# First and second RMS norms staged through PSUM, with the V projection started on the un-normalised input and scaled afterwards

A Trainium2 kernel in raw Bass, reviewed for correctness before it was run.

## The reference

~~~python
import jax, jax.numpy as jnp
from jax import lax
import numpy as np
D_MODEL = 1024
BATCH = 1
SEQ = 512
DEPTH = 1
PLE_DIM = 256
ATTN_HEADS = 8
ATTN_HEAD_DIM = 64
ATTN_WIDTH = ATTN_HEADS * ATTN_HEAD_DIM
Q_BLOCK = 128
CONV_WIDTH = ATTN_WIDTH
CONV_K = 3
N_BRANCH = 2
PEER_HEADS = 8
PEER_NKEYS = 128
PEER_N_EXPERTS = PEER_NKEYS * PEER_NKEYS
PEER_QDIM = 256
PEER_HALF = PEER_QDIM // 2
PEER_TOPK = 16
TOKEN_CHUNK = 128
EPS = 1e-6
IN_SIZES = [ATTN_WIDTH, ATTN_WIDTH, ATTN_WIDTH, ATTN_HEADS,
            CONV_WIDTH, CONV_WIDTH, CONV_WIDTH, D_MODEL, D_MODEL]
IN_TOTAL = sum(IN_SIZES)
IN_SPLITS = np.cumsum(IN_SIZES)[:-1].tolist()
kernel_name = "fox_shortconv_peer_hybrid"
def rmsnorm(x, g):
    xf = x.astype(jnp.float32)
    y = xf * lax.rsqrt(jnp.mean(xf * xf, axis=-1, keepdims=True) + EPS) * g.astype(jnp.float32)
    return y.astype(x.dtype)
def forgetting_attention(q, k, v, f_logit):
    B, S, H, Dh = q.shape
    nb = S // Q_BLOCK
    log_f = jax.nn.log_sigmoid(f_logit.astype(jnp.float32))
    c = jnp.cumsum(log_f, axis=1).transpose(0, 2, 1)
    qb = q.reshape(B, nb, Q_BLOCK, H, Dh).transpose(1, 0, 3, 2, 4)
    cqb = c.reshape(B, H, nb, Q_BLOCK).transpose(2, 0, 1, 3)
    kt = k.transpose(0, 2, 1, 3)
    vt = v.transpose(0, 2, 1, 3)
    k_pos = jnp.arange(S)
    scale = ATTN_HEAD_DIM ** -0.5
    def block(args):
        qi, cqi, i = args
        logits = (jnp.einsum('bhqd,bhkd->bhqk', qi, kt).astype(jnp.float32) * scale
                  + cqi[..., :, None] - c[:, :, None, :])
        q_pos = i * Q_BLOCK + jnp.arange(Q_BLOCK)
        mask = k_pos[None, :] <= q_pos[:, None]
        logits = jnp.where(mask, logits, -jnp.inf)
        w = jax.nn.softmax(logits, axis=-1)
        return jnp.einsum('bhqk,bhkd->bhqd', w.astype(vt.dtype), vt)
    out = lax.map(block, (qb, cqb, jnp.arange(nb)))
    return out.transpose(1, 0, 3, 2, 4).reshape(B, S, H * Dh)
def causal_depthwise_conv(z, w):
    C = z.shape[-1]
    return lax.conv_general_dilated(
        z, w[:, None, :].astype(z.dtype), window_strides=(1,),
        padding=[(CONV_K - 1, 0)], dimension_numbers=('NWC', 'WIO', 'NWC'),
        feature_group_count=C)
def peer(h, w_q, k1, k2, u, v):
    B, S, D = h.shape
    q = jnp.einsum('bsd,dhe->bshe', h, w_q)
    s1 = jnp.einsum('bshe,hne->bshn', q[..., :PEER_HALF], k1).astype(jnp.float32)
    s2 = jnp.einsum('bshe,hne->bshn', q[..., PEER_HALF:], k2).astype(jnp.float32)
    v1, i1 = lax.top_k(s1, PEER_TOPK)
    v2, i2 = lax.top_k(s2, PEER_TOPK)
    cand_s = (v1[..., :, None] + v2[..., None, :]).reshape(B, S, PEER_HEADS, PEER_TOPK * PEER_TOPK)
    cand_i = (i1[..., :, None] * PEER_NKEYS + i2[..., None, :]).reshape(B, S, PEER_HEADS, PEER_TOPK * PEER_TOPK)
    top_s, top_j = lax.top_k(cand_s, PEER_TOPK)
    ids = jnp.take_along_axis(cand_i, top_j, axis=-1)
    gates = jax.nn.softmax(top_s, axis=-1)
    T = B * S
    nc = T // TOKEN_CHUNK
    hf = h.reshape(nc, TOKEN_CHUNK, D)
    idf = ids.reshape(nc, TOKEN_CHUNK, PEER_HEADS, PEER_TOPK)
    gf = gates.reshape(nc, TOKEN_CHUNK, PEER_HEADS, PEER_TOPK)
    def chunk(args):
        hc, ic, gc = args
        u_sel = u[ic]
        act = jax.nn.gelu(jnp.einsum('td,thkd->thk', hc, u_sel), approximate=False)
        wgt = gc.astype(hc.dtype) * act
        return jnp.einsum('thk,thkd->td', wgt, v[ic])
    return lax.map(chunk, (hf, idf, gf)).reshape(B, S, D)
def setup_inputs(seed: int = 0) -> dict:
    key = jax.random.key(seed)
    ks = jax.random.split(key, 20)
    D = D_MODEL
    f32 = jnp.float32
    nrm = lambda k, shape, s: jax.random.normal(k, shape, f32) * s
    return {
        "x": nrm(ks[0], (BATCH, SEQ, D), 1.0),
        "p": nrm(ks[1], (DEPTH, BATCH, SEQ, PLE_DIM), 1.0),
        "g_mix": 1.0 + nrm(ks[2], (DEPTH, D), 0.02),
        "w_in": nrm(ks[3], (DEPTH, D, IN_TOTAL), D ** -0.5),
        "b_f": jax.random.uniform(ks[4], (DEPTH, ATTN_HEADS), f32, 1.0, 6.0),
        "conv_w": nrm(ks[5], (DEPTH, CONV_K, CONV_WIDTH), CONV_K ** -0.5),
        "w_branch": nrm(ks[6], (DEPTH, N_BRANCH, ATTN_WIDTH, D), ATTN_WIDTH ** -0.5),
        "w_out": nrm(ks[7], (DEPTH, D, D), D ** -0.5),
        "g_ffn": 1.0 + nrm(ks[8], (DEPTH, D), 0.02),
        "w_peer_q": nrm(ks[9], (DEPTH, D, PEER_HEADS, PEER_QDIM), D ** -0.5),
        "peer_k1": nrm(ks[10], (DEPTH, PEER_HEADS, PEER_NKEYS, PEER_HALF), PEER_HALF ** -0.5),
        "peer_k2": nrm(ks[11], (DEPTH, PEER_HEADS, PEER_NKEYS, PEER_HALF), PEER_HALF ** -0.5),
        "peer_u": nrm(ks[12], (DEPTH, PEER_N_EXPERTS, D), D ** -0.5),
        "peer_v": nrm(ks[13], (DEPTH, PEER_N_EXPERTS, D), PEER_HEADS ** -0.5),
        "g_ple": 1.0 + nrm(ks[14], (DEPTH, D), 0.02),
        "w_ple_gate": nrm(ks[15], (DEPTH, D, D), D ** -0.5),
        "w_ple_proj": nrm(ks[16], (DEPTH, PLE_DIM, D), PLE_DIM ** -0.5),
        "g_final": 1.0 + nrm(ks[17], (D,), 0.02),
    }
def reference(x, p, g_mix, w_in, b_f, conv_w, w_branch, w_out, g_ffn, w_peer_q,
              peer_k1, peer_k2, peer_u, peer_v, g_ple, w_ple_gate, w_ple_proj, g_final):
    B, S, D = x.shape
    for i in range(DEPTH):
        h = rmsnorm(x, g_mix[i])
        proj = h @ w_in[i]
        q, k, v, f_logit, gb, gc_in, xc, g_attn, g_conv = jnp.split(proj, IN_SPLITS, axis=-1)
        attn = forgetting_attention(
            q.reshape(B, S, ATTN_HEADS, ATTN_HEAD_DIM),
            k.reshape(B, S, ATTN_HEADS, ATTN_HEAD_DIM),
            v.reshape(B, S, ATTN_HEADS, ATTN_HEAD_DIM),
            f_logit + b_f[i])
        conv = gb * causal_depthwise_conv(gc_in * xc, conv_w[i])
        branches = jnp.stack([attn, conv], axis=0)
        y_br = jnp.einsum('nbsc,ncd->nbsd', branches, w_branch[i])
        gates = jax.nn.sigmoid(jnp.stack([g_attn, g_conv], axis=0))
        merged = jnp.sum(gates * y_br, axis=0)
        x = x + merged @ w_out[i]
        x = x + peer(rmsnorm(x, g_ffn[i]), w_peer_q[i], peer_k1[i], peer_k2[i], peer_u[i], peer_v[i])
        ple_gate = jax.nn.sigmoid(rmsnorm(x, g_ple[i]) @ w_ple_gate[i])
        x = x + ple_gate * (p[i] @ w_ple_proj[i])
    return rmsnorm(x, g_final)
_drawn_inputs = setup_inputs
def setup_inputs(seed=0):
    import zlib
    import numpy as np
    out = dict(_drawn_inputs(seed))
    spreads = {}
    factors = {'g_ple': 42.925, 'g_final': 8.249}
    for name, (base, spread) in spreads.items():
        noise = np.random.default_rng([zlib.crc32(name.encode()), seed]).standard_normal(out[name].shape)
        drawn = base * np.exp(spread * noise) if base else spread * noise
        out[name] = __import__('jax').numpy.asarray(drawn.astype(out[name].dtype))
    for name, factor in factors.items():
        out[name] = (out[name] * factor).astype(out[name].dtype)
    return out
~~~

## The kernel before

This version passed the check below.

Parts that the change does not touch are left out, as marked.

~~~python
from contextlib import ExitStack
import concourse.bass as bass
from concourse import mybir
F32 = mybir.dt.float32
F32R = mybir.dt.float32r
BF16 = mybir.dt.bfloat16
U32 = mybir.dt.uint32
ALU = mybir.AluOpType
ACT = mybir.ActivationFunctionType
AX = mybir.AxisListType
P = 128
T = 512
TT = T // P
D = 1024
DC = D // P
HEADS = 8
PAIRS = HEADS // 2
HD = 64
CW = 512
CC = CW // P
TAPS = 3
PH = 8
NK = 128
TOPK = 16
HK = PH * TOPK
EPS = 1e-6
MASKED = -3.0e38
UW = 1024
U_V = 0
U_MIX = U_V + 4
N_MIX = 5 * PAIRS
U_MERGE = U_MIX + N_MIX
N_MERGE = 3 * DC
U_OUT = U_MERGE + N_MERGE
U_PQ = U_OUT + DC
N_PQ = 2 * PH
U_DENSE = U_PQ + N_PQ
GB = 8
GROUPS = NK // GB
EARLY = GROUPS - 1
DENSE = T - P
IN_BUFS = 8
IN_LAG = 4
LEAD = 4
LOW_LAG = 1
POOL_U = 5
PACE = 3.95
TAIL_U = 18
LAST = 4
RING = 8
TILE_ORDER = (1, 2, 3, 0)
BATCH = 16
BATCHES = HK // BATCH
ROWS = 8
ROW_LAG = 5
U_V0 = U_DENSE + NK
U_PLE = U_DENSE + 2 * NK
U_GATE = U_PLE + 3
N_UNITS = U_GATE + DC
END_ORDER = (1, 2, 0, 3)
RAW = 4
SL = 8
MIX = ["q", "k"]
for _i in range(PAIRS):
    MIX += ["C", "x"] + (["q", "k"] if _i < PAIRS - 1 else []) + ["B"]
PAIR_CHUNKS = [36, 36, 40, 32]
AHEAD = 6
# ... lines 68 to 73 left out
GT = 32
CH = T // GT
ZERO = 1024
ZEROS = NK * DENSE // ZERO
HEAD_ORDER = [(0, 0), (0, 1), (0, 2), (0, 3), (1, 0), (0, 4), (1, 1), (0, 5), (1, 2), (0, 6)]
# ... lines 79 to 91 left out
EXP_AT = (3, 16, 32, 48)
def peer_block_kernel(nc, xT, pT, stream, w_f, b_f, conv_w, gains, keysT, gate_dram, gelu_dram, outT):
    ctx = ExitStack()
    with ctx:
        def sb(name, shape, dt, where=ctx):
            return where.enter_context(nc.sbuf_tensor(name, shape, dt))
        score_dram = nc.dram_tensor("score_dram", (NK, P, T), F32, kind="Internal").ap()
        gates = nc.dram_tensor("gates", (P, NK, DENSE), F32, kind="Internal").ap()
        def sem(name):
            return ctx.enter_context(nc.semaphore(name))
# ... lines 102 to 151 left out
        rsum = sb("rsum", [P, 3], F32, att)
        att.close()
        mrg = ExitStack()
        merged = sb("merged", [P, DC, T], F32, mrg)
        sig_a = sb("sig_a", [P, 2, T], F32, mrg)
        sig_c = sb("sig_c", [P, 2, T], F32, mrg)
        mrg.close()
        mix.close()
        gout = sb("gout", [P, 4, T], F32)
        sq1 = gout[:, 0:2, :]
        hf1 = gout[:, 2:4, :]
        score_at = sb("score_at", [P, HK], U32)
        row_at = sb("row_at", [P, HK], U32)
        pick_g = sb("pick_g", [P, HK], F32)
        picked = sb("picked", [P, HK], F32)
        pick_w = sb("pick_w", [P, HK], F32)
        ssq2 = sb("ssq2", [P, TT], F32)
        std2 = sb("std2", [P, TT], F32)
        ssq3 = sb("ssq3", [P, 2, TT], F32)
        bias3 = sb("bias3", [P, TT], F32)
        std3 = sb("std3", [P, TT], F32)
        spare = sb("spare", [P, 2 * TT + 1], F32)
        gate_at = sb("gate_at", [P, TT - 1, HK], U32)
        gate_val = sb("gate_val", [P, TT - 1, HK], F32)
        rt = ExitStack()
        zeros = sb("zeros", [P, ZERO], F32, rt)
        rs = ExitStack()
        keys = sb("keys", [P, N_PQ, NK], F32, rs)
        qT = hf1
        scores = sb("scores", [P, 2, TT, NK], F32, rs)
        cand = sb("cand", [P, PH, TOPK, TOPK], F32, rs)
        v12 = sb("v12", [P, TT, N_PQ, TOPK], F32, rs)
        i12 = sb("i12", [P, TT, N_PQ, TOPK], U32, rs)
        i12b = sb("i12b", [P, N_PQ, TOPK], BF16, rs)
        top = sb("top", [P, PH, TOPK], F32, rs)
        topj = sb("topj", [P, PH, TOPK], U32, rs)
        rank = sb("rank", [P, 2, HK], U32, rs)
        rankb = sb("rankb", [P, 2, HK], BF16, rs)
# ... lines 190 to 208 left out
        emb1 = sb("emb1", [P, TT, T], F32, pl)
        squares = sb("squares", [P, D], F32, pl)
        pl.close()
        emb = [gout, emb1]
        normed = [sg[:].rearrange("p a t -> p (a t)"), upd[:].rearrange("p a t -> p (a t)")]
        xt = [sparse_sum[:]] + [x[:, 2 * t:2 * t + 2, :].rearrange("p a t -> p (a t)") for t in range(1, TT)]
        pairs = [ctx.enter_context(nc.psum_tensor(f"pair{b}", [P, D], F32)) for b in range(4)]
        psum = [pairs[b // 2][:, b % 2 * T:(b % 2 + 1) * T] for b in range(8)]
        x_in = [sem(f"x_in{i}") for i in range(4)]
        const_in = sem("const_in")
        keys_in = sem("keys_in")
        raw_in = [sem(f"raw_in{i}") for i in range(RAW)]
        hi_done = sem("hi_done")
        lo_done = sem("lo_done")
        unit_used = sem("unit_used")
        consts = sem("consts")
        consts2 = sem("consts2")
        sq_ready = sem("sq_ready")
        sq_used = sem("sq_used")
        sum_ready = sem("sum_ready")
        std_ready = sem("std_ready")
        diag_ready = sem("diag_ready")
        row_ready = sem("row_ready")
        hf_ready = sem("hf_ready")
        hh_ready = sem("hh_ready")
        h_ready = sem("h_ready")
        v_out = sem("v_out")
        f_ready = sem("f_ready")
        f_out = sem("f_out")
        f_turned = sem("f_turned")
        f_abs = sem("f_abs")
        f_exp = sem("f_exp")
        f_ln = sem("f_ln")
        logf_ready = sem("logf_ready")
        cum_ready = sem("cum_ready")
        cum_out = sem("cum_out")
# ... lines 245 to 323 left out
            else:
                eng.wait_ge(mix_dve, by_dve(m) + 1)
        def wait_low(eng, n):
            if low_by_dve(n):
                eng.wait_ge(low_own, lows_before(n + 1, True))
            else:
                eng.wait_ge(lo_done, lows_before(n + 1, False))
        @block.sync
        def _(sp):
            for i in range(4):
                sp.dma_start(x[:, 2 * i:2 * i + 2, :], xT[2 * i:2 * i + 2].rearrange("c p t -> p c t")).then_inc(x_in[i], 16)
            def load_block(b):
                if b >= IN_BUFS:
                    sp.wait_ge(w_done, b - IN_BUFS + 1)
                elif b == 0:
                    for r in range(TT - 1):
                        sp.wait_ge(scattered[r], 16 * HK)
                sp.wait_ge(score_kept[b % 4], 16 * (b // 4 + 1))
                sp.dma_start(score_in[:, b % IN_BUFS, :], score_dram[b, :, P:]).then_inc(score_back[b % IN_BUFS], 16)
                sp.dma_start(gate[:, b % IN_BUFS, :], gates[:, b, :]).then_inc(gate_in[b % IN_BUFS], 16)
            gates_flat = gates.rearrange("b a t -> b (a t)")
            def clear_gates(i):
                if i == 0:
                    sp.wait_ge(zero_set, 1)
                sp.dma_start(gates_flat[:, ZERO * i:ZERO * (i + 1)], zeros[:]).then_inc(zero_out, 16)
            for n in range(N_UNITS):
                m = n - U_V0
                for i in range(ZEROS):
                    if U_PQ + 9 + i // 2 == n:
                        clear_gates(i)
                if 0 <= m - IN_LAG < NK:
                    load_block(m - IN_LAG)
                if n >= RAW:
                    wait_low(sp, n - RAW)
                if n == U_PLE:
                    sp.dma_start(raw[:, n % RAW, :].rearrange("p (k t) -> p k t", k=2), pT).then_inc(raw_in[n % RAW], 16)
                elif U_PLE < n < U_GATE:
                    sp.dma_start(raw[:, n % RAW, :], stream[U_PLE + 5 * (n - U_PLE - 1)]).then_inc(raw_in[n % RAW], 16)
                elif n >= U_GATE:
# ... lines 363 to 365 left out
                    sp.dma_start(raw[:, n % RAW, :].rearrange("p (j w) -> p j w", j=4),
                                 part.rearrange("j p w -> p j w")).then_inc(raw_in[n % RAW], 16)
                else:
                    sp.dma_start(raw[:, n % RAW, :], stream[n]).then_inc(raw_in[n % RAW], 16)
            for i, tile in enumerate(END_ORDER):
                for half in range(2):
                    k = 2 * i + half
                    sp.wait_ge(out_ready, k + 1)
                    sp.dma_start(outT[4 * half:4 * (half + 1), :, tile * P:(tile + 1) * P].rearrange("c p t -> p c t"),
                                 outb[:, k % 4, :].rearrange("p (c t) -> p c t", c=4)).then_inc(stored[k % 4], 16)
            for i in range(4):
                sp.wait_ge(stored[i], 32)
        @block.gpsimd
        def _(pool):
            nc.gpsimd.memset(mean_w[:], 1.0 / D).then_inc(consts, 1)
            nc.gpsimd.memset(ones[:], 1.0).then_inc(consts, 1)
            nc.gpsimd.memset(eps[:], EPS).then_inc(consts, 1)
            nc.gpsimd.memset(ident[:], 0.0).then_inc(consts, 1)
            nc.gpsimd.memset(tri[:], 1.0).then_inc(consts, 1)
            nc.gpsimd.memset(mask[:], 0.0).then_inc(consts, 1)
            pool.wait_ge(consts, 6)
            nc.gpsimd.affine_select(out=ident[:], in_=ident[:], compare_op=ALU.not_equal, fill=1.0, base=0,
                                    pattern=[[-1, P]], channel_multiplier=1).then_inc(consts2, 1)
# ... lines 389 to 392 left out
            nc.gpsimd.iota(iota_nk[:], pattern=[[1, NK]], base=0, channel_multiplier=0,
                           allow_small_or_imprecise_dtypes=True).then_inc(consts2, 1)
            nc.gpsimd.iota(iota_k[:], pattern=[[1, TOPK]], base=0, channel_multiplier=0,
                           allow_small_or_imprecise_dtypes=True).then_inc(consts2, 1)
            nc.gpsimd.iota(token[:], pattern=[[P, TT]], base=0, channel_multiplier=1,
                           allow_small_or_imprecise_dtypes=True).then_inc(consts2, 1)
            def low(n):
                if low_by_dve(n):
                    return
                pool.wait_ge(hi_done, n + 1)
                nc.gpsimd.tensor_tensor(wl[:, n % SL, :], raw[:, n % RAW, :], wh[:, n % SL, :].bitcast(F32),
                                        ALU.subtract).then_inc(lo_done, 1)
            gate_list = gates.rearrange("b a t -> (b a t)").unsqueeze(1)
            def scatter(i):
# ... lines 407 to 418 left out
            for n in range(U_PQ + SL):
                low(n)
            pool.wait_ge(unit_used, U_PQ)
            nc.gpsimd.memset(zeros[:], 0.0).then_inc(zero_set, 1)
            for n in range(U_PQ + SL, U_DENSE + SL):
# ... lines 424 to 438 left out
            pool.wait_ge(pick_ready, 2)
            pool.wait_ge(unit_used, U_V0)
            for i in range(4):
                pool.wait_ge(score_kept[i], 16 * (NK // 4))
            for step in range(NK):
                if step >= 1:
                    pool.wait_ge(unit_used, U_V0 + step)
                for k in picks_at(step):
                    pick(k)
# ... lines 448 to 450 left out
        def _(pe):
            def three(out, ah, al, bh, bl, start, stop):
                nc.tensor.matmul(out, ah, bh, start=start, stop=False)
                nc.tensor.matmul(out, ah, bl, start=False, stop=False)
                return nc.tensor.matmul(out, al, bh, start=False, stop=stop)
            def w(part, n, c):
                return part[:, n % SL, c * P:(c + 1) * P]
            def project(n, bank, c0=0, c1=DC):
# ... lines 459 to 462 left out
                if c1 == DC:
                    last.then_inc(unit_used, 1)
                return last
            def project_pair(n, bank, chunks_ready, before):
                wait_low(pe, n + 1)
                for c in range(DC):
                    pe.wait_ge(chunks_ready, before + c + 1)
                    for k in range(2):
                        last = three(psum[bank + k][:], w(wh, n + k, c), w(wl, n + k, c), hh[:, c, :], hl[:, c, :],
                                     c == 0, c == DC - 1)
                        if c == DC - 1:
                            last.then_inc(unit_used, 1)
            def norm_sums(k):
                pe.wait_ge(sq_used, DC * (k + 1))
                for tt in range(TT):
                    last = nc.tensor.matmul(psum[6][:, tt:tt + 1], rstd[:, tt * P:(tt + 1) * P], mean_w[:], start=True, stop=True)
                last.then_inc(sum_ready, 1)
                for tt in range(TT):
                    cols = slice(tt * P, (tt + 1) * P)
                    pe.wait_ge(diag_ready, TT * k + tt + 1)
                    last = nc.tensor.matmul(psum[7][:, cols], ones[:], rstd[:, cols], start=True, stop=True)
                last.then_inc(row_ready, 1)
            pe.wait_ge(consts2, 6)
            norm_sums(0)
            pe.wait_ge(wf_split, 1)
            for j in range(4):
                wait_low(pe, U_V + j)
                for c in (2 * j, 2 * j + 1):
                    pe.wait_ge(h_ready, c + 1)
                    for tt in range(TT):
                        cols = slice(tt * P, (tt + 1) * P)
                        wc = slice((c % 2) * CW, (c % 2 + 1) * CW)
                        last = three(psum[tt][:], hh[:, c, cols], hl[:, c, cols], wh[:, U_V + j, wc], wl[:, U_V + j, wc],
                                     c == 0, c == DC - 1)
                last.then_inc(unit_used, 1)
            for c in range(DC):
                last = three(psum[4][0:HEADS, :], wf_h[:, c, :], wf_l[:, c, :], hh[:, c, :], hl[:, c, :], c == 0, c == DC - 1)
            last.then_inc(f_ready, 1)
            pe.wait_ge(v_out, 1)
            project(U_MIX, 0)
            pe.wait_ge(f_out, 1)
            for tt in range(TT):
                last = nc.tensor.transpose(psum[5][:, tt * HEADS:(tt + 1) * HEADS], f_row[:, tt * P:(tt + 1) * P],
                                           ident[0:HEADS, 0:HEADS])
            last.then_inc(f_turned, 1)
            project(U_MIX + 1, 1)
# ... lines 509 to 515 left out
            def transposes(g):
# ... lines 517 to 522 left out
                last.then_inc(pT_ready, 1)
            def values(g):
                pair, e, qi = g // (2 * TT), (g // TT) % 2, g % TT
                pe.wait_ge(pT_out, g + 1)
# ... lines 527 to 534 left out
            for pair in range(PAIRS):
                for s in range(2 * TT):
# ... lines 537 to 548 left out
                    nc.tensor.matmul(psum[3 + g % 2][:, 0:(qi + 1) * P], qa[rows(e), pair % 2, e, qi * P:(qi + 1) * P],
                                     ka[rows(e), pair % 2, e, 0:(qi + 1) * P], start=True, stop=True).then_inc(logits_ready, 1)
                    if g >= 2:
                        transposes(g - 2)
# ... lines 553 to 564 left out
            for dc in range(DC):
# ... lines 566 to 574 left out
                for br, bh, bl in ((1, conv_h, conv_l), (0, attn_h, attn_l)):
                    if dc == 0 and br == 0:
                        pe.wait_ge(pair_out, PAIRS)
                    for c in range(CC):
                        last = three(psum[b + 2 + br][:], w(wh, n + 2, br * CC + c), w(wl, n + 2, br * CC + c),
                                     bh[:, c, :], bl[:, c, :], c == 0, c == CC - 1)
                last.then_inc(unit_used, 1)
            pe.wait_ge(mg_out, DC - 1)
            project_pair(U_OUT, 0, ml_ready, 0)
            for dc in range(2, DC):
                if dc >= 4:
                    pe.wait_ge(wo_out, dc - 3)
                project(U_OUT + dc, dc % 4)
            norm_sums(1)
            def score(n):
                pe.wait_ge(pq_out, n + 1)
                if n == 0:
                    pe.wait_ge(keys_in, 16)
                if n >= 2:
                    pe.wait_ge(sc_out, n - 1)
                for tt in range(TT):
                    last = nc.tensor.matmul(psum[2 + n % 2][:, tt * NK:(tt + 1) * NK], qT[:, n % 2, tt * P:(tt + 1) * P],
                                            keys[:, n, :], start=True, stop=True)
                last.then_inc(sc_ready, 1)
# ... lines 599 to 606 left out
            def score_chunk(u, c, which):
# ... lines 608 to 616 left out
                if c == DC - 1 and which == 2:
                    last.then_inc(unit_used, 1)
            pe.wait_ge(sc_out, N_PQ)
            def turn_x(tile, pair):
# ... lines 621 to 678 left out
            turn2(2)
            def weights(part, n, parts, k, order):
                return part[:, n % SL, :].rearrange(order, j=4, k=parts)[:, k]
            def embedding(half, tile):
# ... lines 683 to 717 left out
            def turn3(i):
                pe.wait_ge(left3, i + 1)
                if i >= 2:
                    pe.wait_ge(out_ready, 2 * (i - 1))
                turn(xt[END_ORDER[i]], i % 2, turned3, 1 if i == TT - 1 else None)
            for half in range(2):
                for i in range(TT):
                    ple_gate(half, i)
                    if half == 1 and i == 2:
                        turn3(0)
                        turn3(1)
            turn3(2)
            turn3(3)
        @block.scalar
        def _(act):
            for dst, src in ((gain, gains), (wf, w_f), (bfb, b_f), (convw, conv_w)):
                act.dma_start(dst[:], src).then_inc(const_in, 16)
            def high(n):
                act.wait_ge(raw_in[n % RAW], 16 * (n // RAW + 1))
                nc.scalar.activation(wh[:, n % SL, :], raw[:, n % RAW, :], ACT.Copy).then_inc(hi_done, 1)
            def next_high(n):
                if n + SL < N_UNITS:
                    act.wait_ge(unit_used, n + 1)
                    high(n + SL)
            def square(k, sqb, c):
                if c >= 2:
                    act.wait_ge(sq_used, DC * k + c - 1)
                nc.scalar.activation(sqb[:, c % 2, :], x[:, c, :], ACT.Square).then_inc(sq_ready, 1)
            def root(k):
                act.wait_ge(sum_ready, k + 1)
                nc.scalar.activation(factor[:], psum[6][:, 0:TT], ACT.Sqrt, bias=eps[:]).then_inc(std_ready, 1)
            def norm(k, hfb, highs=()):
                root(k)
                for c in range(DC):
                    act.wait_ge(hf_ready, DC * k + c + 1)
                    nc.scalar.activation(hh[:, c, :], hfb[:, c % 2, :], ACT.Copy).then_inc(hh_ready, 1)
                    for after, n in highs:
                        if after == c:
                            high(n)
            for c in range(DC):
                act.wait_ge(x_in[c // 2], 16)
                square(0, sq, c)
            high(0)
            norm(0, hf, highs=((0, 1), (2, 2), (4, 3), (6, 4)))
            for n in range(5, SL):
                high(n)
            for n in range(3):
                next_high(U_V + n)
            act.wait_ge(unit_used, U_V + 4)
            for tt in range(TT):
                last = nc.scalar.activation(v_sb[:, tt, :], psum[tt][:], ACT.Copy)
            last.then_inc(v_out, 1)
            next_high(U_V + 3)
            act.wait_ge(f_ready, 1)
            nc.scalar.activation(f_row[:], psum[4][0:HEADS, :], ACT.Copy).then_inc(f_out, 1)
            act.wait_ge(f_abs, 1)
            nc.scalar.activation(fe[:], fa[:], ACT.Exp, scale=-1.0).then_inc(f_exp, 1)
            act.wait_ge(f_exp, 1)
            nc.scalar.activation(fa[:], fe[:], ACT.Ln, bias=ones[:, 0:1]).then_inc(f_ln, 1)
            def gate_rows(pair):
                if pair == 0:
                    act.wait_ge(cum_out, 2)
                if pair >= 2:
                    act.wait_ge(logits_ready, 2 * TT * (pair - 1))
# ... lines 782 to 785 left out
            def mix_out(m):
                act.wait_ge(unit_used, U_MIX + m + 1)
                kind = MIX[m]
                pair = (m + 3) // 5 if kind in "qk" else (m - 2) // 5
                if kind == "C":
                    if pair >= 1:
                        act.wait_ge(mix_dve, 2 * pair - 1)
                    nc.scalar.activation(c_in, psum[m % 3][:], ACT.Copy).then_inc(mix_act, 1)
                    return
                dst = qa if kind == "q" else ka
# ... lines 796 to 810 left out
            def probs_out(g):
# ... lines 812 to 814 left out
                qi = g % TT
                nc.scalar.activation(probsT[:, 0:(qi + 1) * P], psum[5][:, 0:(qi + 1) * P], ACT.Copy).then_inc(pT_out, 1)
            for pair in range(PAIRS):
                for s in range(2 * TT):
# ... lines 819 to 838 left out
            for dc in range(DC):
                b = 4 * (dc % 2)
                for k, buf in enumerate((sig_a, sig_c)):
                    act.wait_ge(unit_used, U_MERGE + 3 * dc + k + 1)
                    if dc >= 2:
                        act.wait_ge(mg_out, dc - 1)
# ... lines 845 to 851 left out
            for c in range(DC):
                if c == 0:
                    act.wait_ge(unit_used, U_OUT - 1)
                elif c == DC - 1:
                    next_high(U_OUT - 1)
                act.wait_ge(mg_out, c + 1)
                nc.scalar.activation(hh[:, c, :], merged[:, c, :], ACT.Copy).then_inc(mh_ready, 1)
            act.dma_start(keys[:], keysT).then_inc(keys_in, 16)
            for c in range(DC):
                act.wait_ge(wo_out, c + 1)
                square(1, sq1, c)
                if c < DC - 1:
                    next_high(U_OUT + c)
            norm(1, hf1)
            next_high(U_OUT + DC - 1)
            def score_out(n):
                act.wait_ge(sc_ready, n + 1)
                if n >= 2:
                    act.wait_ge(sc_used, n - 1)
                nc.scalar.activation(scores[:, n % 2], psum[2 + n % 2][:].rearrange("p (t n) -> p t n", t=TT),
                                     ACT.Copy).then_inc(sc_out, 1)
            for n in range(N_PQ):
                act.wait_ge(unit_used, U_PQ + n + 1)
                if n >= 2:
                    act.wait_ge(sc_ready, n - 1)
                nc.scalar.activation(qT[:, n % 2, :], psum[n % 2][:], ACT.Copy).then_inc(pq_out, 1)
                next_high(U_PQ + n)
                if n >= 1:
                    score_out(n - 1)
            score_out(N_PQ - 1)
            def scores_out(u):
                act.wait_ge(unit_used, U_DENSE + u + 1)
                if u >= 4:
                    act.wait_ge(score_kept[u % 4], 16 * (u // 4))
                nc.scalar.activation(gout[:, u % 4, :], psum[u % 2][:], ACT.Copy).then_inc(early_done, 1)
                next_high(U_DENSE + u)
                act.wait_ge(early_done, u + 1)
                act.dma_start(score_dram[u], gout[:, u % 4, :]).then_inc(score_kept[u % 4], 16)
            def act_bank(b):
                return psum[6 + b % 2 if b < LEAD else b % 2][:, 0:DENSE]
# ... lines 892 to 900 left out
            def high_act(b):
# ... lines 902 to 904 left out
                if b >= RING:
                    act.wait_ge(unit_used, U_V0 + b - RING + 1)
                nc.scalar.activation(act_h[:, b % RING, :], act_bank(b), ACT.Copy).then_inc(wcopy, 1)
            for u in range(NK):
                for r in range(TT):
# ... lines 910 to 913 left out
                if u == NK - TAIL_U + 2:
                    act.wait_ge(x_turned, 1)
                    nc.scalar.activation(sparse_sum[:], pairs[2][:], ACT.Copy).then_inc(sum_copied, 1)
                step = u - NK
                if step >= -LEAD:
# ... lines 919 to 948 left out
            def embeddings(half, tiles):
                for tile in tiles:
                    i = TT * half + tile
                    act.wait_ge(emb_ready, i + 1)
                    nc.scalar.activation(emb[half][:, tile, :], psum[4 + i % 2], ACT.Copy).then_inc(emb_out, 1)
            std_of(0)
            for n in range(U_PLE - SL, U_PLE - LAST):
# ... lines 956 to 973 left out
            def std3_of(i):
                act.wait_ge(squared3, TT + i + 1)
                nc.scalar.activation(std3[:, i:i + 1], ssq3[:, 1, i:i + 1], ACT.Sqrt, bias=bias3[:, i:i + 1],
                                     scale=1.0 / D).then_inc(std3_ready, 1)
            for step in range(2 * TT):
                half, i = divmod(step, TT)
# ... lines 980 to 998 left out
            right = xt[END_ORDER[TT - 1]][:, T:D]
            nc.scalar.activation(right, right, ACT.Copy, scale=std3[:, TT - 1:TT]).then_inc(right3, 1)
        @block.vector
        def _(dve):
            chain = [0]
            def mark(ins):
                chain[0] += 1
                ins.then_inc(dve_own, 1)
            def link(ins):
                mark(ins)
                dve.wait_ge(dve_own, chain[0])
            def add_square(k, sqb, c):
                dve.wait_ge(sq_ready, DC * k + c + 1)
                if c == 0:
                    nc.vector.tensor_copy(rstd[:], sqb[:, 0, :]).then_inc(sq_used, 1)
                else:
                    dve.wait_ge(sq_used, DC * k + c)
                    nc.vector.tensor_tensor(rstd[:], rstd[:], sqb[:, c % 2, :], ALU.add).then_inc(sq_used, 1)
            def norm(k, hfb):
                dve.wait_ge(std_ready, k + 1)
                link(nc.vector.reciprocal(factor[:], factor[:]))
                for tt in range(TT):
                    nc.vector.tensor_scalar(rstd[:, tt * P:(tt + 1) * P], ident[:], factor[:, tt:tt + 1], None,
                                            ALU.mult).then_inc(diag_ready, 1)
                dve.wait_ge(row_ready, k + 1)
                if k == 3:
                    for c in range(DC):
                        nc.vector.scalar_tensor_tensor(out=outb[:, c, :], in0=x[:, c, :], scalar=gain[:, k, c:c + 1],
                                                       in1=psum[7][:], op0=ALU.mult, op1=ALU.mult).then_inc(out_ready, 1)
                    return
                for c in range(DC + 1):
                    if c < DC:
                        if c >= 2:
                            dve.wait_ge(h_ready, DC * k + c - 1)
                        nc.vector.scalar_tensor_tensor(out=hfb[:, c % 2, :], in0=x[:, c, :], scalar=gain[:, k, c:c + 1],
                                                       in1=psum[7][:], op0=ALU.mult, op1=ALU.mult).then_inc(hf_ready, 1)
                    if c >= 1:
                        dve.wait_ge(hf_ready, DC * k + c)
                        dve.wait_ge(hh_ready, DC * k + c)
                        nc.vector.tensor_tensor(hl[:, c - 1, :], hfb[:, (c - 1) % 2, :], hh[:, c - 1, :].bitcast(F32),
                                                ALU.subtract).then_inc(h_ready, 1)
            for c in range(DC):
                if c == 4:
                    dve.wait_ge(const_in, 64)
                    link(nc.vector.tensor_copy(wf_h[:], wf[:]))
                    nc.vector.tensor_tensor(wf_l[:], wf[:], wf_h[:].bitcast(F32), ALU.subtract).then_inc(wf_split, 1)
                add_square(0, sq, c)
            norm(0, hf)
            link(nc.vector.memset(qa[0:HD, :, 1, :], 0.0))
            link(nc.vector.memset(ka[0:HD, :, 1, :], 0.0))
            nc.vector.memset(qa[0:2, :, 1, :], 1.0)
            nc.vector.memset(ka[0:2, :, 1, :], 1.0)
            nc.vector.memset(qa[HD:HD + 2, :, 0, :], 1.0)
            nc.vector.memset(z[:, 0:TAPS - 1], 0.0)
            link(nc.vector.memset(ka[HD:HD + 2, :, 0, :], 1.0))
            nc.vector.memset(nmax[:], 0.0).then_inc(rows_ready, 1)
            dve.wait_ge(f_turned, 1)
# ... lines 1056 to 1060 left out
            dve.wait_ge(f_ln, 1)
            nc.vector.tensor_tensor(logf[:], fz[:], fa[:], ALU.subtract).then_inc(logf_ready, 1)
            dve.wait_ge(cum_ready, 1)
            nc.vector.tensor_copy(cum[:], psum[5][0:HEADS, :]).then_inc(cum_out, 1)
            nc.vector.tensor_scalar(ncum[:], psum[5][0:HEADS, :], -1.0, None, ALU.mult).then_inc(cum_out, 1)
            def mix_out(m):
                kind, pair = MIX[m], (m - 2) // 5
                dve.wait_ge(unit_used, U_MIX + m + 1)
                if kind == "x":
                    dve.wait_ge(mix_act, by_act(m))
                    nc.vector.tensor_tensor(z[:, TAPS - 1:], psum[m % 3][:], c_in, ALU.mult).then_inc(mix_dve, 1)
                    dve.wait_ge(mix_dve, by_dve(m) + 1)
                    link(nc.vector.tensor_scalar(cv, z[:, 2:2 + T], convw[:, 2, pair:pair + 1], None, ALU.mult))
# ... lines 1074 to 1076 left out
                    return
                nc.vector.tensor_tensor(cv, psum[m % 3][:], cv, ALU.mult).then_inc(mix_dve, 1)
                dve.wait_ge(mix_dve, by_dve(m) + 1)
                link(nc.vector.tensor_copy(conv_h[:, pair, :], cv))
                link(nc.vector.tensor_tensor(conv_l[:, pair, :], cv, conv_h[:, pair, :].bitcast(F32), ALU.subtract))
            def pair_done(pair):
# ... lines 1083 to 1085 left out
                nc.vector.tensor_tensor(attn_l[:, pair, :], bank[:], attn_h[:, pair, :].bitcast(F32),
                                        ALU.subtract).then_inc(pair_out, 1)
            for pair in range(PAIRS):
                for s in range(2 * TT):
# ... lines 1090 to 1099 left out
                    nc.vector.tensor_reduce(nmax[:, g % 3:g % 3 + 1], bank[:, 0:(qi + 1) * P], AX.X, ALU.max,
                                            negate=True).then_inc(max_ready, 1)
                    dve.wait_ge(exp_done, g + 1)
                    link(nc.vector.reciprocal(rsum[:, g % 3:g % 3 + 1], rsum[:, g % 3:g % 3 + 1]))
                    row = probs[g % 3][:, 0:(qi + 1) * P]
                    nc.vector.tensor_scalar(row, row, rsum[:, g % 3:g % 3 + 1], None, ALU.mult).then_inc(probs_ready, 1)
                    if pair >= 1 and s == 3:
                        pair_done(pair - 1)
            pair_done(PAIRS - 1)
            def split_merged(c):
                dve.wait_ge(mg_out, c + 1)
                dve.wait_ge(mh_ready, c + 1)
                nc.vector.tensor_tensor(hl[:, c, :], merged[:, c, :], hh[:, c, :].bitcast(F32), ALU.subtract).then_inc(ml_ready, 1)
            for dc in range(DC):
                b = 4 * (dc % 2)
                if dc == DC - 1:
                    for c in range(DC - 1):
                        split_merged(c)
                dve.wait_ge(unit_used, U_MERGE + 3 * dc + 3)
                dve.wait_ge(sig_done, 2 * dc + 2)
                mark(nc.vector.tensor_tensor(sig_a[:, dc % 2, :], psum[b + 2][:], sig_a[:, dc % 2, :], ALU.mult))
                link(nc.vector.tensor_tensor(sig_c[:, dc % 2, :], psum[b + 3][:], sig_c[:, dc % 2, :], ALU.mult))
                nc.vector.tensor_tensor(merged[:, dc, :], sig_a[:, dc % 2, :], sig_c[:, dc % 2, :], ALU.add).then_inc(mg_out, 1)
            split_merged(DC - 1)
            for dc in range(DC):
                dve.wait_ge(unit_used, U_OUT + dc + 1)
                nc.vector.tensor_tensor(x[:, dc, :], psum[dc % 4][:], x[:, dc, :], ALU.add).then_inc(wo_out, 1)
                if dc >= 1:
                    add_square(1, sq1, dc - 1)
            add_square(1, sq1, DC - 1)
            norm(1, hf1)
            def low(n):
                dve.wait_ge(hi_done, n + 1)
                nc.vector.tensor_tensor(wl[:, n % SL, :], raw[:, n % RAW, :], wh[:, n % SL, :].bitcast(F32),
                                        ALU.subtract).then_inc(low_own, 1)
            routed = [0.0]
            low_due = [U_DENSE + POOL_U + SL]
            def beside(us):
                routed[0] += us
                if routed[0] >= PACE:
# ... lines 1140 to 1162 left out
            for r, tt in enumerate(TILE_ORDER):
# ... lines 1164 to 1169 left out
                nc.vector.tensor_tensor(top[:], top[:], gsum[:, 1, :].unsqueeze(2).to_broadcast([P, PH, TOPK]),
                                        ALU.subtract).then_inc(top_ready, 1)
                tj = topj[:].rearrange("p h k -> p (h k)")
                mark(nc.vector.tensor_scalar(rank[:, 0, :], tj, 4, None, ALU.logical_shift_right))
# ... lines 1174 to 1382 left out
def kernel(**inputs):
# ... lines 1384 to 1401 left out
    args = {n: nc.dram_tensor(n, v.shape, mybir.dt.from_np(v.dtype), kind="ExternalInput").ap() for n, v in arrays.items()}
    gate_dram = nc.dram_tensor("gate_dram", (CH, P, NK, GT), F32, kind="Internal").ap()
    gelu_dram = nc.dram_tensor("gelu_dram", (GB * EARLY, P, T), F32, kind="Internal").ap()
    outT = nc.dram_tensor("outT", (DC, P, T), F32, kind="ExternalOutput").ap()
# ... lines 1406 to 1409 left out
~~~

## The change

The V projection no longer waits for the normalised chunks of the first RMS norm. It multiplies the high and low parts of `x * gain` by the weights as soon as chunks arrive, and the per-token factor is applied when V is copied out of PSUM. The squares and normalised chunks of norms 0 and 1 move from SBUF scratch into PSUM banks 4 and 5. The loads of x are interleaved with the first weight units, and the Sqrt table is touched early, so TensorE starts sooner.

~~~diff
--- before.py
+++ after.py
@@ -157,10 +157,8 @@
         sig_c = sb("sig_c", [P, 2, T], F32, mrg)
         mrg.close()
         mix.close()
         gout = sb("gout", [P, 4, T], F32)
-        sq1 = gout[:, 0:2, :]
-        hf1 = gout[:, 2:4, :]
         score_at = sb("score_at", [P, HK], U32)
         row_at = sb("row_at", [P, HK], U32)
         pick_g = sb("pick_g", [P, HK], F32)
         picked = sb("picked", [P, HK], F32)
@@ -176,9 +174,9 @@
         rt = ExitStack()
         zeros = sb("zeros", [P, ZERO], F32, rt)
         rs = ExitStack()
         keys = sb("keys", [P, N_PQ, NK], F32, rs)
-        qT = hf1
+        qT = gout[:, 2:4, :]
         scores = sb("scores", [P, 2, TT, NK], F32, rs)
         cand = sb("cand", [P, PH, TOPK, TOPK], F32, rs)
         v12 = sb("v12", [P, TT, N_PQ, TOPK], F32, rs)
         i12 = sb("i12", [P, TT, N_PQ, TOPK], U32, rs)
@@ -214,8 +212,9 @@
         xt = [sparse_sum[:]] + [x[:, 2 * t:2 * t + 2, :].rearrange("p a t -> p (a t)") for t in range(1, TT)]
         pairs = [ctx.enter_context(nc.psum_tensor(f"pair{b}", [P, D], F32)) for b in range(4)]
         psum = [pairs[b // 2][:, b % 2 * T:(b % 2 + 1) * T] for b in range(8)]
         x_in = [sem(f"x_in{i}") for i in range(4)]
+        gain_in = sem("gain_in")
         const_in = sem("const_in")
         keys_in = sem("keys_in")
         raw_in = [sem(f"raw_in{i}") for i in range(RAW)]
         hi_done = sem("hi_done")
@@ -231,8 +230,10 @@
         row_ready = sem("row_ready")
         hf_ready = sem("hf_ready")
         hh_ready = sem("hh_ready")
         h_ready = sem("h_ready")
+        xh_ready = sem("xh_ready")
+        xl_ready = sem("xl_ready")
         v_out = sem("v_out")
         f_ready = sem("f_ready")
         f_out = sem("f_out")
         f_turned = sem("f_turned")
@@ -329,9 +330,9 @@
             else:
                 eng.wait_ge(lo_done, lows_before(n + 1, False))
         @block.sync
         def _(sp):
-            for i in range(4):
+            def load_x(i):
                 sp.dma_start(x[:, 2 * i:2 * i + 2, :], xT[2 * i:2 * i + 2].rearrange("c p t -> p c t")).then_inc(x_in[i], 16)
             def load_block(b):
                 if b >= IN_BUFS:
                     sp.wait_ge(w_done, b - IN_BUFS + 1)
@@ -347,8 +348,10 @@
                     sp.wait_ge(zero_set, 1)
                 sp.dma_start(gates_flat[:, ZERO * i:ZERO * (i + 1)], zeros[:]).then_inc(zero_out, 16)
             for n in range(N_UNITS):
                 m = n - U_V0
+                for i in {0: (0,), 1: (1,), 2: (2, 3)}.get(n, ()):
+                    load_x(i)
                 for i in range(ZEROS):
                     if U_PQ + 9 + i // 2 == n:
                         clear_gates(i)
                 if 0 <= m - IN_LAG < NK:
@@ -476,28 +479,40 @@
                 pe.wait_ge(sq_used, DC * (k + 1))
                 for tt in range(TT):
                     last = nc.tensor.matmul(psum[6][:, tt:tt + 1], rstd[:, tt * P:(tt + 1) * P], mean_w[:], start=True, stop=True)
                 last.then_inc(sum_ready, 1)
+            def norm_rows(k):
                 for tt in range(TT):
                     cols = slice(tt * P, (tt + 1) * P)
                     pe.wait_ge(diag_ready, TT * k + tt + 1)
                     last = nc.tensor.matmul(psum[7][:, cols], ones[:], rstd[:, cols], start=True, stop=True)
                 last.then_inc(row_ready, 1)
+            def values(j, part, weights, first, last_part):
+                for c in (2 * j, 2 * j + 1):
+                    if part is hl:
+                        pe.wait_ge(xl_ready, c + 1)
+                    elif first:
+                        pe.wait_ge(xh_ready, c + 1)
+                    for tt in range(TT):
+                        last = nc.tensor.matmul(psum[tt][:], part[:, c, tt * P:(tt + 1) * P],
+                                                weights[:, U_V + j, (c % 2) * CW:(c % 2 + 1) * CW],
+                                                start=first and c == 0, stop=last_part and c == DC - 1)
+                return last
             pe.wait_ge(consts2, 6)
-            norm_sums(0)
+            for j in range(4):
+                pe.wait_ge(hi_done, U_V + j + 1)
+                values(j, hh, wh, True, False)
+                if j == 1:
+                    norm_sums(0)
+                values(j, hl, wh, False, False)
+                wait_low(pe, U_V + j)
+                values(j, hh, wl, False, True).then_inc(unit_used, 1)
+                if j == 1:
+                    norm_rows(0)
             pe.wait_ge(wf_split, 1)
-            for j in range(4):
-                wait_low(pe, U_V + j)
-                for c in (2 * j, 2 * j + 1):
-                    pe.wait_ge(h_ready, c + 1)
-                    for tt in range(TT):
-                        cols = slice(tt * P, (tt + 1) * P)
-                        wc = slice((c % 2) * CW, (c % 2 + 1) * CW)
-                        last = three(psum[tt][:], hh[:, c, cols], hl[:, c, cols], wh[:, U_V + j, wc], wl[:, U_V + j, wc],
-                                     c == 0, c == DC - 1)
-                last.then_inc(unit_used, 1)
             for c in range(DC):
-                last = three(psum[4][0:HEADS, :], wf_h[:, c, :], wf_l[:, c, :], hh[:, c, :], hl[:, c, :], c == 0, c == DC - 1)
+                pe.wait_ge(h_ready, c + 1)
+                last = three(psum[6][0:HEADS, :], wf_h[:, c, :], wf_l[:, c, :], hh[:, c, :], hl[:, c, :], c == 0, c == DC - 1)
             last.then_inc(f_ready, 1)
             pe.wait_ge(v_out, 1)
             project(U_MIX, 0)
             pe.wait_ge(f_out, 1)
@@ -585,8 +600,9 @@
                 if dc >= 4:
                     pe.wait_ge(wo_out, dc - 3)
                 project(U_OUT + dc, dc % 4)
             norm_sums(1)
+            norm_rows(1)
             def score(n):
                 pe.wait_ge(pq_out, n + 1)
                 if n == 0:
                     pe.wait_ge(keys_in, 16)
@@ -729,48 +745,67 @@
             turn3(2)
             turn3(3)
         @block.scalar
         def _(act):
-            for dst, src in ((gain, gains), (wf, w_f), (bfb, b_f), (convw, conv_w)):
+            act.dma_start(gain[:], gains).then_inc(gain_in, 16)
+            for dst, src in ((wf, w_f), (bfb, b_f), (convw, conv_w)):
                 act.dma_start(dst[:], src).then_inc(const_in, 16)
             def high(n):
                 act.wait_ge(raw_in[n % RAW], 16 * (n // RAW + 1))
                 nc.scalar.activation(wh[:, n % SL, :], raw[:, n % RAW, :], ACT.Copy).then_inc(hi_done, 1)
             def next_high(n):
                 if n + SL < N_UNITS:
                     act.wait_ge(unit_used, n + 1)
                     high(n + SL)
-            def square(k, sqb, c):
+            def square(k, c):
                 if c >= 2:
                     act.wait_ge(sq_used, DC * k + c - 1)
-                nc.scalar.activation(sqb[:, c % 2, :], x[:, c, :], ACT.Square).then_inc(sq_ready, 1)
+                nc.scalar.activation(psum[4 + c % 2], x[:, c, :], ACT.Square).then_inc(sq_ready, 1)
             def root(k):
                 act.wait_ge(sum_ready, k + 1)
                 nc.scalar.activation(factor[:], psum[6][:, 0:TT], ACT.Sqrt, bias=eps[:]).then_inc(std_ready, 1)
-            def norm(k, hfb, highs=()):
-                root(k)
-                for c in range(DC):
-                    act.wait_ge(hf_ready, DC * k + c + 1)
-                    nc.scalar.activation(hh[:, c, :], hfb[:, c % 2, :], ACT.Copy).then_inc(hh_ready, 1)
-                    for after, n in highs:
-                        if after == c:
-                            high(n)
+            def normed_high(k, c):
+                act.wait_ge(hf_ready, DC * k + c + 1)
+                nc.scalar.activation(hh[:, c, :], psum[4 + c % 2], ACT.Copy).then_inc(hh_ready, 1)
+            def plain_high(k, high_part, c):
+                nc.scalar.activation(high_part[:, c, :], x[:, c, :], ACT.Copy, scale=gain[:, k, c:c + 1]).then_inc(xh_ready, 1)
+            act.wait_ge(consts, 6)
+            nc.scalar.activation(spare[:, 0:1], eps[:], ACT.Sqrt)
+            act.wait_ge(gain_in, 16)
+            for i in range(2):
+                act.wait_ge(x_in[i], 16)
+                plain_high(0, hh, 2 * i)
+                plain_high(0, hh, 2 * i + 1)
+                if i == 0:
+                    high(0)
+                square(0, 2 * i)
+                square(0, 2 * i + 1)
+            high(1)
+            for i in range(2, 4):
+                act.wait_ge(x_in[i], 16)
+                square(0, 2 * i)
+                square(0, 2 * i + 1)
+            for c in range(4, DC):
+                plain_high(0, hh, c)
+            high(2)
+            root(0)
+            high(3)
             for c in range(DC):
-                act.wait_ge(x_in[c // 2], 16)
-                square(0, sq, c)
-            high(0)
-            norm(0, hf, highs=((0, 1), (2, 2), (4, 3), (6, 4)))
-            for n in range(5, SL):
-                high(n)
+                if c == 6:
+                    act.wait_ge(unit_used, U_V + 4)
+                    for tt in range(TT):
+                        last = nc.scalar.activation(v_sb[:, tt, :], psum[tt][:], ACT.Copy, scale=factor[:, tt:tt + 1])
+                    last.then_inc(v_out, 1)
+                elif c % 2 == 0:
+                    act.wait_ge(unit_used, U_V + c // 2 + 1)
+                normed_high(0, c)
+                if c < 4:
+                    high(4 + c)
             for n in range(3):
                 next_high(U_V + n)
-            act.wait_ge(unit_used, U_V + 4)
-            for tt in range(TT):
-                last = nc.scalar.activation(v_sb[:, tt, :], psum[tt][:], ACT.Copy)
-            last.then_inc(v_out, 1)
             next_high(U_V + 3)
             act.wait_ge(f_ready, 1)
-            nc.scalar.activation(f_row[:], psum[4][0:HEADS, :], ACT.Copy).then_inc(f_out, 1)
+            nc.scalar.activation(f_row[:], psum[6][0:HEADS, :], ACT.Copy).then_inc(f_out, 1)
             act.wait_ge(f_abs, 1)
             nc.scalar.activation(fe[:], fa[:], ACT.Exp, scale=-1.0).then_inc(f_exp, 1)
             act.wait_ge(f_exp, 1)
             nc.scalar.activation(fa[:], fe[:], ACT.Ln, bias=ones[:, 0:1]).then_inc(f_ln, 1)
@@ -858,12 +893,14 @@
                 nc.scalar.activation(hh[:, c, :], merged[:, c, :], ACT.Copy).then_inc(mh_ready, 1)
             act.dma_start(keys[:], keysT).then_inc(keys_in, 16)
             for c in range(DC):
                 act.wait_ge(wo_out, c + 1)
-                square(1, sq1, c)
+                square(1, c)
                 if c < DC - 1:
                     next_high(U_OUT + c)
-            norm(1, hf1)
+            root(1)
+            for c in range(DC):
+                normed_high(1, c)
             next_high(U_OUT + DC - 1)
             def score_out(n):
                 act.wait_ge(sc_ready, n + 1)
                 if n >= 2:
@@ -1006,45 +1043,51 @@
                 ins.then_inc(dve_own, 1)
             def link(ins):
                 mark(ins)
                 dve.wait_ge(dve_own, chain[0])
-            def add_square(k, sqb, c):
+            def add_square(k, c):
                 dve.wait_ge(sq_ready, DC * k + c + 1)
                 if c == 0:
-                    nc.vector.tensor_copy(rstd[:], sqb[:, 0, :]).then_inc(sq_used, 1)
+                    nc.vector.tensor_copy(rstd[:], psum[4]).then_inc(sq_used, 1)
                 else:
                     dve.wait_ge(sq_used, DC * k + c)
-                    nc.vector.tensor_tensor(rstd[:], rstd[:], sqb[:, c % 2, :], ALU.add).then_inc(sq_used, 1)
-            def norm(k, hfb):
+                    nc.vector.tensor_tensor(rstd[:], psum[4 + c % 2], rstd[:], ALU.add).then_inc(sq_used, 1)
+            def norm(k):
                 dve.wait_ge(std_ready, k + 1)
                 link(nc.vector.reciprocal(factor[:], factor[:]))
                 for tt in range(TT):
                     nc.vector.tensor_scalar(rstd[:, tt * P:(tt + 1) * P], ident[:], factor[:, tt:tt + 1], None,
                                             ALU.mult).then_inc(diag_ready, 1)
                 dve.wait_ge(row_ready, k + 1)
-                if k == 3:
-                    for c in range(DC):
-                        nc.vector.scalar_tensor_tensor(out=outb[:, c, :], in0=x[:, c, :], scalar=gain[:, k, c:c + 1],
-                                                       in1=psum[7][:], op0=ALU.mult, op1=ALU.mult).then_inc(out_ready, 1)
-                    return
                 for c in range(DC + 1):
                     if c < DC:
                         if c >= 2:
                             dve.wait_ge(h_ready, DC * k + c - 1)
-                        nc.vector.scalar_tensor_tensor(out=hfb[:, c % 2, :], in0=x[:, c, :], scalar=gain[:, k, c:c + 1],
+                        nc.vector.scalar_tensor_tensor(out=psum[4 + c % 2], in0=x[:, c, :], scalar=gain[:, k, c:c + 1],
                                                        in1=psum[7][:], op0=ALU.mult, op1=ALU.mult).then_inc(hf_ready, 1)
                     if c >= 1:
                         dve.wait_ge(hf_ready, DC * k + c)
                         dve.wait_ge(hh_ready, DC * k + c)
-                        nc.vector.tensor_tensor(hl[:, c - 1, :], hfb[:, (c - 1) % 2, :], hh[:, c - 1, :].bitcast(F32),
+                        nc.vector.tensor_tensor(hl[:, c - 1, :], psum[4 + (c - 1) % 2], hh[:, c - 1, :].bitcast(F32),
                                                 ALU.subtract).then_inc(h_ready, 1)
-            for c in range(DC):
-                if c == 4:
-                    dve.wait_ge(const_in, 64)
-                    link(nc.vector.tensor_copy(wf_h[:], wf[:]))
-                    nc.vector.tensor_tensor(wf_l[:], wf[:], wf_h[:].bitcast(F32), ALU.subtract).then_inc(wf_split, 1)
-                add_square(0, sq, c)
-            norm(0, hf)
+            def plain_low(k, high_part, low_part, c):
+                dve.wait_ge(xh_ready, DC * k + c + 1)
+                nc.vector.scalar_tensor_tensor(out=low_part[:, c, :], in0=x[:, c, :], scalar=gain[:, k, c:c + 1],
+                                               in1=high_part[:, c, :].bitcast(F32), op0=ALU.mult,
+                                               op1=ALU.subtract).then_inc(xl_ready, 1)
+            for i in range(2):
+                plain_low(0, hh, hl, 2 * i)
+                plain_low(0, hh, hl, 2 * i + 1)
+                add_square(0, 2 * i)
+                add_square(0, 2 * i + 1)
+            for c in range(4, DC):
+                add_square(0, c)
+            for c in range(4, DC):
+                plain_low(0, hh, hl, c)
+            dve.wait_ge(const_in, 48)
+            link(nc.vector.tensor_copy(wf_h[:], wf[:]))
+            nc.vector.tensor_tensor(wf_l[:], wf[:], wf_h[:].bitcast(F32), ALU.subtract).then_inc(wf_split, 1)
+            norm(0)
             link(nc.vector.memset(qa[0:HD, :, 1, :], 0.0))
             link(nc.vector.memset(ka[0:HD, :, 1, :], 0.0))
             nc.vector.memset(qa[0:2, :, 1, :], 1.0)
             nc.vector.memset(ka[0:2, :, 1, :], 1.0)
@@ -1124,11 +1167,11 @@
             for dc in range(DC):
                 dve.wait_ge(unit_used, U_OUT + dc + 1)
                 nc.vector.tensor_tensor(x[:, dc, :], psum[dc % 4][:], x[:, dc, :], ALU.add).then_inc(wo_out, 1)
                 if dc >= 1:
-                    add_square(1, sq1, dc - 1)
-            add_square(1, sq1, DC - 1)
-            norm(1, hf1)
+                    add_square(1, dc - 1)
+            add_square(1, DC - 1)
+            norm(1)
             def low(n):
                 dve.wait_ge(hi_done, n + 1)
                 nc.vector.tensor_tensor(wl[:, n % SL, :], raw[:, n % RAW, :], wh[:, n % SL, :].bitcast(F32),
                                         ALU.subtract).then_inc(low_own, 1)
~~~

## The check

The check is the build for the chip, then a run in the instruction-level simulator with its race detector on. The run must end, and the outputs must be finite and agree with the reference within bounds. The ways it can end:

A. it passes
B. a data race: two accesses to the same memory (SBUF, PSUM or DRAM) that nothing orders, a PSUM bank conflict among them
C. a semaphore race: a wait that different increments can meet, or an increment or clear that is not ordered with a wait and can change what the wait sees
D. deadlock or hang: instructions wait on each other for ever, whether the build finds the cycle, the simulator stops, or the run times out
E. NaN or inf turns up in an output or on the way
F. wrong values: finite, but they differ from the reference by more than the check allows
G. a read of memory that was never written or still holds another tile's data, or an access out of bounds
H. the build refuses the kernel: no space, an operand or instruction that the hardware rules do not allow, or a check of the builder such as low-precision accumulation
I. the chip stops the program with an error

## The review, before the run

**hh and hl written twice (highest risk).** They first hold `x*gain` for V, then the normalised h.
- ACT overwrites `hh[:, c, :]` in `normed_high(0, c)`. At c=0, 2, 4 it waits `unit_used` ≥ 1, 2, 3 through `U_V + c // 2 + 1`, and at c=6 it waits for `U_V + 4`.
- Unit j reads chunks 2j and 2j+1. Its increment sits on the last `values(j, hh, wl, False, True)`, after the hl pass, so each overwrite follows every read.
- DVE rewrites `hl[c-1]` only after `hh_ready` ≥ c, which inherits that wait.
- `plain_low` reads of hh finish before `xl_ready`, which PE awaits before `unit_used`.

**Deadlock.**
- ACT issues plain_high 0,1, high(0), squares 0,1, plain_high 2,3, squares 2,3, high(1), squares 4–7, plain_high 4–7, high(2), root(0), high(3).
- DVE issues lows 0,1, adds 0,1, lows 2,3, adds 2–7, lows 4–7, then norm(0).
- Square 2 needs `sq_used` ≥ 1, which is available after add 0.
- PE reaches `norm_sums(0)` inside j=1. It needs `hi_done` 2, `xh_ready` 4 and `sq_used` 8, and ACT and DVE supply all of these before they block on `root(0)` and `std_ready`.
- `norm_rows(0)` needs `diag_ready`, which needs `std_ready`.
- Units 2 and 3 need `hi_done` 3 and 4. `high(2)` precedes root and `high(3)` precedes the loop, so the wait at c=6 is met.
- `high(4)` needs raw slot 0 again, and SP reloads it after low 0.

**Banks 4 and 5.**
- Square c waits `sq_used` ≥ 8k+c-1, so ACT writes one bank while DVE reads the other.
- In norm, DVE writes chunk c only after `h_ready` of c-2. It reads chunk c-1 only after ACT's `hh_ready`.
- The switch from squares to normalised chunks passes through PE sums and root.
- For k=1, the last merge step (dc=7) uses banks 4–7. ACT has read 4 and 5 itself and has waited `mg_out` 8. U_OUT stays in banks 0–3.
- The f transposes into bank 5 follow `h_ready` 8 and `f_out`.

**Bank 6.** The f projection moved from bank 4. Its first matmul waits `h_ready` 1, which follows root's read of bank 6. ACT's copy to `f_row` precedes later PE use through `f_out`.

**Accumulation.** `start=first and c == 0` fires once per bank 0–3, and stop fires on the last hh·wl matmul of c=7. The norm matmuls in between use banks 6 and 7, so they clear no V written-bits (the Trainium skill's page on PSUM limits a clear to the bank written).

**Constants.** `const_in` now totals 48 and the visible wait is 48. `gain_in` is awaited by ACT, and DVE's gain reads follow through `xh_ready`. x reaches DVE and PE by the same path.

**Operands.**
- Each DVE instruction has at most one PSUM tensor input, and its PSUM outputs are F32.
- ACT.Copy with a `[P,1]` scale was already in use.
- hh and hl are still written in their own dtype by ACT and DVE.
- The two Python functions named `values` do not clash, because the first is used before the second is defined.

**Numerics.** `factor[p, tt]` belongs to token tt·128+p, which is the partition layout of `v_sb[:, tt, :]`. ACT reads it after the reciprocal, since it has already waited `hf_ready` 6. Gain acts per channel before the matmul and the reciprocal root per token after it, which is algebraically exact. All three split products remain, so precision is like before.

**Least trusted.** `nc.scalar.activation(spare[:, 0:1], eps[:], ACT.Sqrt)` runs at the very start. `spare` is allocated after `mix.close()`, roughly 10.8 KB into reused space, so it aliases some mix-phase buffer. Anything there that ACT or DVE writes later is ordered behind this write. Trouble needs those four bytes to fall in an early DMA target (wf, bfb, convw) or in a Pool constant still being built. These are small, and the large attention buffers fill most of that space. The layout is in omitted lines, as is any second wait on `const_in`, so neither is fully closed.

A 88%, B 5%, C 1%, D 2%, E 0.5%, F 2%, G 0.5%, H 1%, I 0%.

Forecast: A.

## The result

The version passed the check. It also gave the right result on a Trainium2 chip.

## Which parts matter

Each of these was run through the same check:

- the change without its part at lines 480 to 589 (from `for tt in range(TT):`) of the kernel before: deadlocked ("DeadlockException: Deadlock detected! / simulate(): machine quiescent with 54 timeline(s) still parked — deadlock: /   core 0 I-12504: parked on SemWait { wait: SyncWait { sync_type: semaphore, id: 113, ant_name: Some("unit_used"), wait_mode: sem_ge_imm, wait_value: Some(1), wait_reg: None }, receive_overhead_ns: 4 }")

## Why

The riskiest place is `hh` and `hl`, which now hold two things in turn: the split of `x * gain` for V, then the split of the normalised input.

**The order that carries it.** In PE's code, unit j reads chunks 2j and 2j+1 and then does `values(j, hh, wl, False, True).then_inc(unit_used, 1)`. That part waits on `xh_ready` and `xl_ready`, not on `h_ready`. In ACT's code, `act.wait_ge(unit_used, U_V + c // 2 + 1)` stands before `normed_high(0, c)` at c = 0, 2, 4, and the wait for `U_V + 4` stands before c = 6. So ACT waits for 1, 2, 3, 4, and each pair of chunks is overwritten only after its last V read. DVE rewrites `hl` behind `hh_ready`, which follows the same wait.

**The run with a part left out.** It deadlocked, with a wait for `unit_used` at 1 among the parked ones. The left-out part is PE's, so the old V loop came back.
- In PE's order, `pe.wait_ge(h_ready, c + 1)` comes before unit 0's increment of `unit_used`.
- In ACT's order, the wait for `unit_used` ≥ 1 comes before `normed_high(0, 0)`, which posts `hh_ready` 1.
- In DVE's order, the wait for `hh_ready` 1 comes before the first `h_ready`.

PE waits for DVE, DVE for ACT, and ACT for PE. ACT does reach this wait, because the old `norm_sums(0)` stood before the V loop and lets `root(0)` pass. The message names no engine; that the parked wait is ACT's follows from the code.

**The sums inside unit 1.** `norm_sums(0)` waits for `sq_used` 8. All eight squares stand before `root(0)` on ACT, and all eight adds stand before `norm(0)` on DVE, so neither engine is blocked first. `high(2)` and `high(3)` come before ACT's chunk loop, so units 2 and 3 get their weights. Placing `high(3)` and the highs after it behind the c = 6 wait would close a cycle, since unit 3 waits for `hi_done` 4 (not run).

**Banks 4 and 5.** From c = 2 on, square c waits for `sq_used` ≥ 8k + c − 1, so add c − 2 has left its bank. In the norm, DVE rewrites a bank only after `h_ready` of chunk c − 2, and reads a chunk back only after `hh_ready`, so it never reads a bank beside ACT. Between the two uses lie `sum_ready` and `std_ready`.

**Bank 6 for the forget logits.** PE now starts that product at `h_ready` 1, while the norm still uses banks 4 and 5. Keeping `psum[4]` would have let PE write a bank that DVE and ACT use (not run). Bank 6 is free, because ACT's `root(0)` has read it before `h_ready` 1.

**Open sums.** V holds one group open in each of banks 0 to 3, started by `start=first and c == 0`. The norm products start groups in banks 6 and 7 only, so they leave V's written-bits alone.

**Numbers.** The gain is per channel and goes in before the product. The factor is per token, which is the partition of `v_sb[:, tt, :]`, and is applied by `scale=factor[:, tt:tt + 1]`. ACT reads it after `hf_ready` 6, hence after the reciprocal. Reading it right after `root(0)` could have given the standard deviation instead of its inverse (not run).

**Not settled.** No run removes a single wait, so the need for each one rests on the code. What lies under `spare[:, 0:1]` early on is in lines left out; the pass with the race detector on speaks against a conflict there. The left-out part also held the move to bank 6 and `norm_rows(1)`, which that run does not test apart, since it stopped earlier.

## On a chip

The chip run is reported right, so wrong values on silicon are not the open point. A run or two cannot show every timing of ACT and DVE on banks 4 and 5: the Trainium skill's page on PSUM says that two engines on one bank and quadrant at once raise an error, and that near the edge of the overlap reads can go wrong without one. That they never overlap rests on the semaphore waits in the code.

## The review in hindsight

The forecast was right. The step that decided it was checking the double use of `hh` and `hl` against both engines' order: "Unit j reads chunks 2j and 2j+1. Its increment sits on the last `values(j, hh, wl, False, True)`, after the hl pass, so each overwrite follows every read." The run with PE's part left out shows that wait holding ACT back, though not that it is enough: the same ACT wait, met by the old V loop that needs `h_ready` first, hangs at `unit_used` 1.

The deadlock trace has one small gap. It says that for `norm_sums(0)` PE "needs `hi_done` 2, `xh_ready` 4 and `sq_used` 8". PE must also finish unit 0 first, which takes `xl_ready` 2 and the low part of unit 0 through `wait_low(pe, U_V + j)`. Both come early: DVE's first two `plain_low` calls stand ahead of its adds, and the low part, on Pool, waits for `high(0)`. So the conclusion stands. The trace also passes over `wf_split`, which DVE posts before `norm(0)`.

The doubt about `spare` was a fair one to name. It was sized from the declarations and left open where the layout is not printed.

## What to carry to other kernels

When a buffer is given an earlier first use and a later rewrite, check the waits on both sides together: the rewriter must wait for the last early read, and the early reader must no longer wait for anything that depends on what the rewriter does after that wait. The run with only one side changed hung at the first such wait. When scratch moves into PSUM, list each engine's accesses by bank, reads included, since two engines on one bank and quadrant at once collide even when both read.
